# A change to a kernel

A Trainium2 kernel in raw Bass. Each change is traced through the code before it is run; then its result is given, and at the end why.

## The inputs

From the reference program:

~~~python
D_MODEL = 2048
BATCH = 1
SEQ = 256
DEPTH = 2
MIX_WIDTH = D_MODEL
MLSTM_WIDTH = MIX_WIDTH // 2
MLSTM_HEADS = 4
MLSTM_DV = MLSTM_WIDTH // MLSTM_HEADS
MLSTM_DK = MLSTM_DV // 2
MLSTM_CHUNK = 64
POOL_WIDTH = MIX_WIDTH - MLSTM_WIDTH
POOL_WINDOWS = (2, 4, 8, 16)
POOL_GROUP = POOL_WIDTH // len(POOL_WINDOWS)
EVEN_SIZES = (MLSTM_HEADS * MLSTM_DK, MLSTM_HEADS * MLSTM_DK, MLSTM_WIDTH, MLSTM_WIDTH, MLSTM_HEADS, MLSTM_HEADS, POOL_WIDTH)
EVEN_IN = sum(EVEN_SIZES)
GLA_HEADS = 4
GLA_DK_TOTAL = D_MODEL // 2
GLA_DV_TOTAL = D_MODEL
GLA_DK = GLA_DK_TOTAL // GLA_HEADS
GLA_DV = GLA_DV_TOTAL // GLA_HEADS
GLA_GATE_RANK = 16
GLA_TAU = 16.0
GLA_CHUNK = 32
ODD_SIZES = (GLA_DK_TOTAL, GLA_DK_TOTAL, GLA_DV_TOTAL, GLA_DV_TOTAL, GLA_GATE_RANK)
ODD_IN = sum(ODD_SIZES)
PEER_KEYS = 128
PEER_EXPERTS = PEER_KEYS * PEER_KEYS
PEER_HEADS = 8
PEER_QDIM = 256
PEER_HALF = PEER_QDIM // 2
PEER_TOPK = 16
PEER_BLOCK = 128
N_EVEN = (DEPTH + 1) // 2
N_ODD = DEPTH // 2
def setup_inputs(seed: int = 0) -> dict:
    key = jax.random.key(seed)
    ks = jax.random.split(key, 21)
    f32 = jnp.float32
    def nrm(k, shape, std):
        return jax.random.normal(k, shape, f32) * std
    def gain(k, shape):
        return 1.0 + 0.02 * jax.random.normal(k, shape, f32)
    return {
        'x': jax.random.normal(ks[0], (BATCH, SEQ, D_MODEL), f32),
        'e_norm': gain(ks[1], (N_EVEN, D_MODEL)),
        'e_w_in': nrm(ks[2], (N_EVEN, D_MODEL, EVEN_IN), D_MODEL ** -0.5),
        'e_b_igate': nrm(ks[3], (N_EVEN, MLSTM_HEADS), 0.1),
        'e_b_fgate': 3.0 + nrm(ks[4], (N_EVEN, MLSTM_HEADS), 0.5),
        'e_head_gain': gain(ks[5], (N_EVEN, MLSTM_WIDTH)),
        'e_w_pool': nrm(ks[6], (N_EVEN, len(POOL_WINDOWS), POOL_GROUP, POOL_GROUP), POOL_GROUP ** -0.5),
        'e_pool_scale': gain(ks[7], (N_EVEN, POOL_WIDTH)),
        'e_w_out': nrm(ks[8], (N_EVEN, MIX_WIDTH, D_MODEL), MIX_WIDTH ** -0.5),
        'o_norm': gain(ks[9], (N_ODD, D_MODEL)),
        'o_w_in': nrm(ks[10], (N_ODD, D_MODEL, ODD_IN), D_MODEL ** -0.5),
        'o_w_gate': nrm(ks[11], (N_ODD, GLA_GATE_RANK, GLA_DK_TOTAL), GLA_GATE_RANK ** -0.5),
        'o_b_gate': nrm(ks[12], (N_ODD, GLA_DK_TOTAL), 0.1),
        'o_head_gain': gain(ks[13], (N_ODD, GLA_DV_TOTAL)),
        'o_w_out': nrm(ks[14], (N_ODD, GLA_DV_TOTAL, D_MODEL), GLA_DV_TOTAL ** -0.5),
        'f_norm': gain(ks[15], (DEPTH, D_MODEL)),
        'f_w_q': nrm(ks[16], (DEPTH, D_MODEL, PEER_HEADS * PEER_QDIM), D_MODEL ** -0.5),
        'f_sub_keys': nrm(ks[17], (DEPTH, PEER_HEADS, 2, PEER_KEYS, PEER_HALF), PEER_HALF ** -0.5),
        'f_u': nrm(ks[18], (DEPTH, PEER_EXPERTS, D_MODEL), D_MODEL ** -0.5),
        'f_v': nrm(ks[19], (DEPTH, PEER_EXPERTS, D_MODEL), PEER_HEADS ** -0.5),
        'final_norm': gain(ks[20], (D_MODEL,)),
    }
def setup_inputs(seed=0):
    import zlib
    import numpy as np
    out = dict(_drawn_inputs(seed))
    spreads = {}
    factors = {'e_b_igate': 200.0, 'o_head_gain': 28.488, 'final_norm': 23.652}
    for name, (base, spread) in spreads.items():
        noise = np.random.default_rng([zlib.crc32(name.encode()), seed]).standard_normal(out[name].shape)
        drawn = base * np.exp(spread * noise) if base else spread * noise
        out[name] = jnp.asarray(drawn.astype(out[name].dtype))
    for name, factor in factors.items():
        out[name] = (out[name] * factor).astype(out[name].dtype)
    return out
~~~

## The kernel

This version passes the check below. Parts that the changes do not touch are left out, as marked.

~~~python
from contextlib import ExitStack
import concourse.bass as bass
import numpy as np
from concourse import mybir
F32 = mybir.dt.float32
F32R = mybir.dt.float32r
BF16 = mybir.dt.bfloat16
U32 = mybir.dt.uint32
ALU = mybir.AluOpType
ACT = mybir.ActivationFunctionType
AX = mybir.AxisListType
P = 128
D = 2048
T = 256
TB = T // P
KB = D // P
EPS = 1e-6
M_HEADS, M_DK, M_DV = 4, 128, 256
M_WIDTH = M_HEADS * M_DV
POOL_WINDOWS = (2, 4, 8, 16)
POOL_GROUP = 256
G_HEADS, G_DK, G_DV = 4, 256, 512
G_RANK = 16
G_TAU = 16.0
G_SUB = 16
N_KEYS = 128
HEADS = 8
TOPK = 16
ITEMS = TB * HEADS
# ... lines 30 to 36 stand in the diff
V_TURN = 8
SLAB = 1024
RING = 4
HELD = 3
NEG = -1e30
PHASES = [("qk", 0, 16), ("v", 0, 16), ("p", 0, 16), ("o", 0, 16), ("out", 0, 32), ("wq", 0, 32),
          ("u", 0, 256), ("vt", 0, 256),
          ("qk", 1, 32), ("r", 1, 32), ("v", 1, 32), ("out", 1, 32), ("wq", 1, 32),
          ("u", 1, 256), ("vt", 1, 256)]
SLAB0, _n = {}, 0
for _name, _layer, _k in PHASES:
    SLAB0[_name, _layer] = _n
    _n += _k
BLOCK0, _n = {}, 0
for _name, _layer, _k in PHASES:
    BLOCK0[_name, _layer] = _n
    if _name == "u":
        _n += DIRECT
    elif _name not in ("v", "vt", "out"):
# ... lines 56 to 68 left out
def decoder_kernel(nc, x_in, dense0, dense1, u0, u1, v_tab, keys, gains, last_gain, gates_in, w_pool, inv_count,
                   w_glow, w_gate, out):
    ctx = ExitStack()
    with ctx:
        def sb(name, shape, dt=F32):
            return ctx.enter_context(nc.sbuf_tensor(name, shape, dt))
        def S(name):
            return ctx.enter_context(nc.semaphore(name))
        spill = nc.dram_tensor("x_spill", (P, TB * D), F32).ap()
        big = sb("big", [P, 32768])
        act_hi_t = sb("act_hi_t", [P, KB, T], F32R)
        act_lo_t = sb("act_lo_t", [P, KB, T], F32R)
        ring_base = nc.sbuf_base
        w_raw = sb("w_raw", [P, RING, SLAB])
        w_lo = nc.alloc_sbuf_tensor_at("w_lo", [P, RING, SLAB], F32R, offset=ring_base)
        w_hi = sb("w_hi", [P, RING, SLAB], F32R)
        gain = sb("gain", [P, 128])
        gbias = sb("gbias", [P, 2])
        ones = sb("ones", [P, P])
        iota = sb("iota", [P, TOPK])
        iota2 = sb("iota2", [P, P, 2], BF16)
        ident = sb("ident", [P, P])
        zrow = sb("zrow", [1, P])
        epst = sb("epst", [P, 1])
        credit = sb("credit", [1, 2])
        tri01 = sb("tri01", [P, T])
# ... lines 95 to 112 stand in the diff
        s_gain = S("s_gain")
        s_consts = S("s_consts")
        s_spill = S("s_spill")
        s_reload = S("s_reload")
        s_keys = S("s_keys")
        s_out = S("s_out")
        s_hi = S("s_hi")
        s_lo = S("s_lo")
        s_used = S("s_used")
        s_evac = S("s_evac")
        s_vevac = S("s_vevac")
# ... lines 124 to 177 left out
        s_sc = S("s_sc")
        s_cvs = S("s_cvs")
        s_cexp = S("s_cexp")
        s_slots = S("s_slots")
        s_jt_ps = S("s_jt_ps")
        s_jt = S("s_jt")
        s_key1 = S("s_key1")
        s_hot1 = S("s_hot1")
        s_hot2 = S("s_hot2")
        s_hot_free = S("s_hot_free")
# ... lines 188 to 193 stand in the diff
        def at(o, n, k=None):
            a = big[:, o:o + n]
            return a if k is None else a.rearrange("p (k t) -> p k t", k=k)
        def pool_bank(j):
            return ps[:, (5, 6, 7, 2)[j // 2], T * (j % 2):T * (j % 2) + T]
        SCORES_AT, OUTPUTS_AT = (0, 1, 3, 5), (2, 4, 6, 7)
        V_BANKS = ((0, 1), (2, 7))
        O_BANK = 3
        def o_sum(h):
            return ps[:, 5 + h % 2, 0:T]
# ... lines 204 to 212 left out
        def bank(b, n=512, k=None):
            a = ps[:, b, 0:n]
            return a if k is None else a.rearrange("p (k t) -> p k t", k=k)
        def banks(b, nb):
            return ps[:, b:b + nb, :].rearrange("p b n -> p (b n)")
        G_NORM = [0, 16, 32, 48]
        G_EH, G_PS, G_OH, G_BG = 64, 72, 80, 96
# ... lines 220 to 229 left out
        def turned(j):
            b, o = j // 4 * 2, P * (j % 4)
            return ps[:, b:b + 2, o:o + P]
# ... lines 233 to 278 left out
        def _(pool):
# ... lines 280 to 318 left out
            pool.memset(credit[:, :], 0.0).then_inc(s_hot_free, 2)
            pool.wait_ge(s_hot_free, 2)
            pool.memset(credit[:, :], 0.0).then_inc(s_g, 4)
            pool.wait_ge(s_g, 4)
# ... lines 323 to 325 left out
            def whole(fill):
                for c in range(CHUNKS):
                    pool.wait_ge(s_alo, KB * fill + 2 * c + 2)
                    pool.tensor_tensor(at(HT + 512 * c, 512, 2), act_hi_t[:, 2 * c:2 * c + 2, :].bitcast(F32),
                                       act_lo_t[:, 2 * c:2 * c + 2, :].bitcast(F32), ALU.add).then_inc(s_h, 1)
# ... lines 331 to 333 left out
            pool.wait_ge(s_evac, BLOCK0["o", 0])
# ... lines 335 to 339 left out
            for g in range(4):
# ... lines 341 to 344 left out
                pool.tensor_tensor(pt, src, pt, ALU.subtract).then_inc(s_mixed, 1)
            def exponents():
# ... lines 347 to 350 left out
                pool.tensor_tensor(at(O_QE, 2048).rearrange("p (g t) -> p g t", t=G_SUB), b3,
                                   b3[:, :, mid:mid + 1].broadcast_to([P, 128, G_SUB]), ALU.subtract).then_inc(s_karg, 1)
                for g in range(T // G_SUB):
                    s0, n = g // G_PER * P, G_SUB * (g % G_PER + 1)
                    ref = G_SUB * g + mid
                    if g == 2:
                        for o, t in ((O_QX, P), (O_KX, 0)):
                            pool.tensor_tensor(at(o, 1024, 8), b8[:, :, t:t + P],
                                               b8[:, :, P - 1:P].broadcast_to([P, 8, P]), ALU.subtract).then_inc(s_karg, 1)
                    if g >= KE_BUFS:
                        pool.wait_ge(s_att_ps, att_count(g - KE_BUFS))
                    pool.tensor_tensor(ke_buf(g)[:, :, 0:n], b8[:, :, s0:s0 + n],
                                       b8[:, :, ref:ref + 1].broadcast_to([P, 8, n]), ALU.subtract).then_inc(s_karg, 1)
            for layer in range(2):
# ... lines 365 to 373 left out
                pool.memset(at(DIRECT * T, (N_KEYS - DIRECT) * T), 1.0).then_inc(s_ones, 1)
# ... lines 375 to 377 left out
                if layer == 1:
                    pool.wait_ge(s_used, SLAB0["vt", 1] + N_KEYS + RING)
# ... lines 380 to 386 left out
        def _(act):
            pending = [None]
            count = [0]
            def chain(ins):
                ins.then_inc(s_act, 1)
                count[0] += 1
                act.wait_ge(s_act, count[0])
            def hi(slot, n):
                act.wait_ge(s_landed[slot], (n // RING + 1) * 16 if isinstance(n, int) else (n - slot) * 4 + 16)
                act.activation(w_hi[:, slot, :], w_raw[:, slot, :], ACT.Copy).then_inc(s_hi, 1)
# ... lines 397 to 406 left out
            def stream(name, layer, nblocks, evac, after=None):
# ... lines 408 to 424 left out
                def last():
# ... lines 426 to 430 left out
            def block_to(name, layer, o, func=ACT.Copy, width=T, skip=0, scale=1.0, hi_part=None):
                n0 = SLAB0[name, layer]
                turnwise = [0]
                def evac(b):
                    if isinstance(b, int):
                        par = b % 2
                        dst = at(o + skip + b * width, T)
                    else:
                        par = 1 - turnwise[0] % 2
                        turnwise[0] += 1
                        dst = big[:, bass.ds(b * width + (o + skip), T)]
                    act.wait_ge(s_used, b * 2 + (n0 + 2))
                    act.activation(dst, bank(par, T), func, scale=scale).then_inc(s_evac, 1)
                return evac
            def v_groups(layer, ngroups, o, row):
                n0 = SLAB0["v", layer]
                for g in range(ngroups):
# ... lines 448 to 455 left out
                    def evac(g=g):
                        act.wait_ge(s_used, n0 + 8 * g + 8)
                        for tb in range(TB):
                            act.activation(at(o + row * tb + 512 * g, 512), bank(3 + 2 * (g % 2) + tb),
                                           ACT.Copy).then_inc(s_vevac, 1)
# ... lines 461 to 470 left out
            def deviation(k, tb):
                act.wait_ge(s_msum, TB * k + tb + 1)
                act.activation(root[:, tb:tb + 1], msum[:, tb:tb + 1], ACT.Sqrt, bias=epst[:, 0:1],
                               scale=1.0 / D).then_inc(s_root, 1)
# ... lines 475 to 481 left out
            def turned_hi(k):
                for j in range(KB):
                    if j % 4 == 0:
                        act.wait_ge(s_turned, TB * KB * k + KB + j + 4)
                    act.activation(act_hi_t[:, j, :].rearrange("p (b t) -> p b t", b=TB), turned(j), ACT.Copy,
                                   scale=gain[:, G_NORM[k] + j:G_NORM[k] + j + 1]).then_inc(s_ahi, 1)
# ... lines 488 to 505 left out
            def chunk_hi(c):
                act.activation(act_hi_t[:, 2 * c:2 * c + 2, :], at(HT + 512 * c, 512, 2), ACT.Copy).then_inc(s_ahi, 2)
            def even():
# ... lines 509 to 519 left out
                act.activation(rows(5), rows(1), ACT.Exp, scale=-1.0).then_inc(s_floor, 1)
# ... lines 521 to 530 left out
                def roots():
                    for c in range(2):
                        act.wait_ge(s_ssq_ps, c + 1)
                        act.activation(at(E_PE + 512 * c, 512), bank(3 + c), ACT.Sqrt, bias=epst[:, 0:1],
                                       scale=1.0 / M_DV).then_inc(s_hstd, 1)
                def pooled(tiles):
                    for j in tiles:
                        act.wait_ge(s_pool_ps, j // 2 * 2 + 2)
                        act.activation(at(HT + T * j, T), pool_bank(j), ACT.Copy,
                                       scale=gain[:, G_PS + j:G_PS + j + 1]).then_inc(s_pool_out, 1)
# ... lines 541 to 564 left out
            def odd():
                deviations(2)
                norm(2, SLAB0["qk", 1])
                def gl_copy():
                    act.wait_ge(s_gl_ps, 1)
                    act.activation(big[0:G_RANK, O_GLT:O_GLT + T], ps[0:G_RANK, 7, 0:T], ACT.Copy).then_inc(s_gl, 1)
                def o_root(h):
                    act.wait_ge(s_ssq_ps, 2 + h + 1)
                    act.activation(at(O_B + T * h, T), o_sum(h), ACT.Sqrt, bias=epst[:, 0:1],
                                   scale=1.0 / G_DV).then_inc(s_hstd, 1)
# ... lines 575 to 579 left out
                def k_exp(g):
                    if g == 2:
                        for o, sign in ((O_QX, 1.0), (O_KX, -1.0)):
                            act.wait_ge(s_karg, 4 if o == O_QX else 5)
                            act.activation(at(o, 1024), at(o, 1024), ACT.Exp, scale=sign / G_TAU).then_inc(s_kexp, 1)
# ... lines 585 to 587 left out
                    act.activation(ke, ke, ACT.Exp, scale=-1.0 / G_TAU).then_inc(s_kexp, 1)
                def q_exp():
                    act.wait_ge(s_karg, 1)
                    act.activation(at(O_QE, 2048), at(O_QE, 2048), ACT.Exp, scale=1.0 / G_TAU).then_inc(s_kexp, 1)
# ... lines 592 to 605 left out
                def v_evac(g):
                    act.wait_ge(s_used, SLAB0["v", 1] + 8 * g + 8)
                    for tb in range(TB):
                        act.activation(at(O_V + 2048 * tb + 512 * g, 512), bank(V_BANKS[g % 2][tb]),
                                       ACT.Copy).then_inc(s_vevac, 1)
                def o_evac(h):
                    act.wait_ge(s_o_ps, h + 1)
                    act.activation(at(O_KE + 1024 * h, 1024), banks(O_BANK, 2), ACT.Square).then_inc(s_osq, 1)
                    act.activation(at(HT + 1024 * h, 1024), banks(O_BANK, 2), ACT.Copy).then_inc(s_o, 1)
                act.wait_ge(s_evac, BLOCK0["out", 1])
# ... lines 616 to 640 left out
            def experts(layer):
# ... lines 642 to 645 left out
                def q_evac(b):
                    if isinstance(b, int):
                        par = b % 2
                    else:
                        par = 1 - q_turn[0] % 2
                        q_turn[0] += 1
                    act.wait_ge(s_used, b * 2 + (qbase + 2))
                    if not (isinstance(b, int) and b < 2 and layer == 0):
                        act.wait_ge(s_sc_ps, b + 16 * layer)
                    act.activation(at(K_QS + T * par, T), bank(par, T), ACT.Copy).then_inc(s_evac, 1)
                s_turn = [0]
                def sc_save(q):
                    if isinstance(q, int):
                        if q < 0:
                            return
                        par, head = q % 2, q // 2
                        act.wait_ge(s_sc_ps, 16 * layer + q + 2)
                        act.activation(sc[:, :, head, par, :], bank(2 + par, T, TB), ACT.Copy).then_inc(s_sc, 1)
                    else:
                        par = s_turn[0] % 2
                        s_turn[0] += 1
                        act.wait_ge(s_sc_ps, q + (16 * layer + 2))
                        src = big[:, bass.ds(q * P + K_SC, 2048 + P)]
                        dst = src.rearrange("p (a n) -> p a n", n=P)[:, 0:17:16, :]
                        act.activation(dst, bank(2 + par, T, TB), ACT.Copy).then_inc(s_sc, 1)
                stream("wq", layer, 16, q_evac, after=sc_save)
                ahead(SLAB0["u", layer])
                ubase = SLAB0["u", layer]
                def ge(b, par, first=False):
                    act.wait_ge(s_used, b * 2 + (ubase + 2))
                    dst = at(b * T, T) if isinstance(b, int) else big[:, bass.ds(b * T, T)]
                    act.activation(dst, bank(par, T), ACT.Gelu).then_inc(s_evac, 1)
                act.wait_ge(s_spill, 16 * PIECES * (layer + 1))
                ge(0, 0)
                for s in range(4):
                    hi(s, ubase + 4 + s)
                    if s % 2:
                        ge(s // 2 + 1, (s // 2 + 1) % 2)
                def u_turn(i):
                    for s in range(8):
                        hi(s % 4, i * 8 + (ubase + s))
                        if s % 2:
                            ge(i * 4 + (s // 2 - 1), (s // 2 + 1) % 2)
                with act.Fori(1, SC_FIRST - 1) as i:
                    u_turn(i)
                act.wait_ge(s_cvs, layer + 1)
                act.activation(cv[:, :, :], cv[:, :, :], ACT.Exp).then_inc(s_cexp, 1)
                u_turn(SC_FIRST - 1)
# ... lines 694 to 702 stand in the diff
                                ge(b, b % 2)
                            else:
                                inside(b, (s // 2 + 1) % 2)
                mix_turn(SC_FIRST)
                with act.Fori(SC_FIRST + 1, N_KEYS // 4) as i:
                    mix_turn(i)
                vbase = SLAB0["vt", layer]
# ... lines 710 to 717 stand in the diff
                c_hi(1, 1)
                inside(N_KEYS - 1, 1)
                hi(2, vbase + 2)
                hi(3, vbase + 3)
                def v_blocks(i, blocks):
                    for q in blocks:
                        hi(2 * q % 4, i * 2 * V_TURN + (vbase + 2 * q))
                        c_hi(i * V_TURN + q, q)
                        hi(2 * q % 4 + 1, i * 2 * V_TURN + (vbase + 2 * q + 1))
                v_blocks(0, range(2, V_TURN))
                act.wait_ge(s_mix, (N_KEYS - DIRECT) * (layer + 1))
                with act.Fori(1, N_KEYS // V_TURN - 1) as i:
                    v_blocks(i, range(V_TURN))
                i = N_KEYS // V_TURN - 1
                v_blocks(i, range(V_TURN - 4))
                for s in range(8):
                    hi(s % 4, vbase + 2 * N_KEYS - 8 + s)
                    if s < 4:
                        c_hi(N_KEYS - 4 + s, V_TURN - 4 + s)
# ... lines 737 to 743 left out
            for c in range(2):
                act.activation(at(F_OUT + D + 512 * c, 512), at(F_SCALED + 512 * c, 512), ACT.Copy,
                               scale=rroot[:, 1:2]).then_inc(s_fin_act, 1)
        @block.vector
        def _(dve):
            count = [0]
            def chain(ins):
                ins.then_inc(s_vec, 1)
                count[0] = count[0] + 1
                dve.wait_ge(s_vec, count[0])
            def lo(slot, n):
                dve.wait_ge(s_hi, n + 1)
                dve.tensor_tensor(w_lo[:, slot, :], w_raw[:, slot, :], w_hi[:, slot, :].bitcast(F32),
                                  ALU.subtract).then_inc(s_lo, 1)
            def ahead(n0):
                for s in range(RING):
                    lo(s, n0 + s)
# ... lines 761 to 771 left out
            def residual(layer):
                n0 = SLAB0["out", layer]
                for s in range(RING, 32):
                    lo(s % RING, n0 + s)
                    if s % 8 == 3:
                        g = s // 8 - 1
                        dve.wait_ge(s_used, n0 + 8 * g + 8)
                        for tb in range(TB):
                            dve.tensor_tensor(xs(tb, g), xs(tb, g), bank(OUT_BANKS[layer][g % 2][tb]),
                                              ALU.add).then_inc(s_xadd, 1)
                k = 2 * layer + 1
                for tb in range(TB):
# ... lines 784 to 787 left out
                    dve.tensor_tensor(xs(tb, 3), xs(tb, 3), bank(OUT_BANKS[layer][1][tb]), ALU.add).then_inc(s_xadd, 1)
                    deviation(k, tb)
            def deviation(k, tb):
                dve.wait_ge(s_square, 8 * k + (8 if tb else FIRST_DONE[k]))
                dve.tensor_reduce(msum[:, tb:tb + 1], ssq[:, 4 * tb:4 * tb + 4], AX.X, ALU.add).then_inc(s_msum, 1)
# ... lines 793 to 796 left out
                else:
                    chain(ins)
                    dve.tensor_scalar(diag[:, tb, :], ident[:, :], rroot[:, tb:tb + 1], None, ALU.mult).then_inc(s_diag, 1)
            def turned_lo(k, fill):
                for j in range(KB):
                    if j % 4 == 0:
                        dve.wait_ge(s_ahi, KB * fill + j + 4)
                    dve.scalar_tensor_tensor(out=act_lo_t[:, j, :].rearrange("p (b t) -> p b t", b=TB), in0=turned(j),
                                             scalar=gain[:, G_NORM[k] + j:G_NORM[k] + j + 1],
                                             in1=act_hi_t[:, j, :].bitcast(F32).rearrange("p (b t) -> p b t", b=TB),
                                             op0=ALU.mult, op1=ALU.subtract).then_inc(s_alo, 1)
# ... lines 808 to 811 left out
            def chunk_lo(fill, c):
                dve.wait_ge(s_ahi, KB * fill + 2 * c + 2)
                dve.tensor_tensor(act_lo_t[:, 2 * c:2 * c + 2, :], at(HT + 512 * c, 512, 2),
                                  act_hi_t[:, 2 * c:2 * c + 2, :].bitcast(F32), ALU.subtract).then_inc(s_alo, 2)
# ... lines 816 to 821 left out
            def even():
# ... lines 823 to 845 left out
                dve.tensor_tensor(rows(1), rows(0), rows(3), ALU.add).then_inc(s_rows, 1)
                v_groups(0, 2)
                ahead(SLAB0["p", 0])
                def masked(h):
                    dve.wait_ge(s_d_ps, h + 1)
                    dve.tensor_tensor(at(E_PE + 384 * h, 384), bank(3 + h % 2, 384), at(E_MASK, 384),
                                      ALU.add).then_inc(s_dm, 1)
                def weights(h):
# ... lines 854 to 856 left out
                    dve.scalar_tensor_tensor(out=pe_h, in0=bank(5 + h % 2, 384), scalar=M_DK ** -0.5, in1=pe_h,
                                             op0=ALU.mult, op1=ALU.mult).then_inc(s_s, 1)
                def output(h):
# ... lines 860 to 865 left out
                    dve.tensor_tensor(at(HT + 2048 + 512 * h, 512, 2), bank(7, 512, 2),
                                      stdv[:, :].unsqueeze(1).broadcast_to([P, 2, T]), ALU.mult).then_inc(s_hn, 1)
# ... lines 868 to 879 left out
                def gated(h):
                    dve.wait_ge(s_evac, BLOCK0["o", 0] + 2 * h + 2)
                    y = at(HT + 2048 + 512 * h, 512)
                    dve.tensor_tensor(y, y, at(E_SO + 512 * h, 512), ALU.mult).then_inc(s_y, 1)
# ... lines 884 to 902 left out
            def odd():
# ... lines 904 to 911 left out
                def magnitude():
                    biased(1)
                    dve.wait_ge(s_bias, 2)
                    dve.scalar_tensor_tensor(out=at(O_KE + 2048, 2048), in0=at(O_KE, 2048), scalar=-1.0,
                                             in1=at(O_KE, 2048), op0=ALU.mult, op1=ALU.max).then_inc(s_la, 1)
# ... lines 917 to 926 left out
                def q_mul():
                    dve.wait_ge(s_evac, BLOCK0["qk", 1] + 8)
                    dve.wait_ge(s_kexp, 1)
                    dve.scalar_tensor_tensor(out=at(O_QE, 2048), in0=at(O_QE, 2048), scalar=G_DK ** -0.5,
                                             in1=at(O_Q, 2048), op0=ALU.mult, op1=ALU.mult).then_inc(s_ke, 1)
                def k_mul(g):
                    if g == 2:
                        dve.wait_ge(s_kexp, 4)
                        dve.scalar_tensor_tensor(out=at(O_QX, 1024, 8), in0=at(O_QX, 1024, 8), scalar=G_DK ** -0.5,
                                                 in1=at(O_Q, 2048, 8)[:, :, P:T], op0=ALU.mult,
                                                 op1=ALU.mult).then_inc(s_ke, 1)
                        dve.wait_ge(s_kexp, 5)
                        dve.tensor_tensor(at(O_KX, 1024, 8), at(O_KX, 1024, 8), at(O_K, 2048, 8)[:, :, 0:P],
                                          ALU.mult).then_inc(s_ke, 1)
                    s0, n = g // G_PER * P, G_SUB * (g % G_PER + 1)
                    dve.wait_ge(s_evac, BLOCK0["r", 1])
                    dve.wait_ge(s_kexp, exp_count(g))
                    ke = ke_buf(g)[:, :, 0:n]
                    dve.tensor_tensor(ke, ke, at(O_K, 2048, 8)[:, :, s0:s0 + n], ALU.mult).then_inc(s_ke, 1)
                def causal():
                    dve.wait_ge(s_att_ps, T // G_SUB + 1)
                    for hp in range(2):
                        dve.tensor_tensor(at(O_ATT + 512 * hp, 512, 2), bank(3 + hp, 512, 2),
                                          tri01[:, :].unsqueeze(1).broadcast_to([P, 2, T]), ALU.mult).then_inc(s_att, 1)
                        dve.tensor_tensor(at(O_ATT + 1024 + 512 * hp, 512, 2)[:, :, P:T],
                                          bank(5 + hp, 512, 2)[:, :, P:T],
                                          tri01[:, 0:P].unsqueeze(1).broadcast_to([P, 2, P]), ALU.mult).then_inc(s_att, 1)
# ... lines 954 to 964 left out
                def head(h, half):
# ... lines 966 to 970 left out
                    for c in (2 * h + half,):
# ... lines 972 to 976 left out
                        dve.tensor_tensor(at(HT + 512 * c, 512), at(HT + 512 * c, 512), at(O_R + 512 * c, 512),
                                          ALU.mult).then_inc(s_y, 1)
# ... lines 979 to 1011 left out
            def topk_steps(i):
# ... lines 1013 to 1036 left out
                yield lambda: tk_chain(dve.tensor_tensor(
                    pick.rearrange("p (c k j) -> p c k j", c=2, j=TOPK),
                    pick.rearrange("p (c k j) -> p c k j", c=2, j=TOPK),
                    sif.rearrange("p (c j) -> p c j", c=2).unsqueeze(2).broadcast_to([P, 2, TOPK, TOPK]), ALU.mult))
                if isinstance(i, int):
                    de, dc = e12[:, :, i, :], cv[:, i, :]
                else:
                    de = e12[:, :, bass.ds(i, 1), :].rearrange("p c a k -> p c (a k)")
                    dc = cv[:, bass.ds(i, 1), :].rearrange("p a k -> p (a k)")
                yield lambda: tk_chain(dve.tensor_reduce(de, pick.rearrange("p (c k j) -> p c k j", c=2, j=TOPK), AX.X, ALU.add))
                yield lambda: tk_chain(dve.tensor_copy(dc, tv))
            def experts(layer):
                norm(2 * layer + 1, FILL["k", layer], SLAB0["wq", layer])
                ubase = SLAB0["u", layer]
                def topk_turn(item, n0, slabs):
# ... lines 1052 to 1055 left out
                    for s in slabs:
                        lo(s % 4, n0 + s)
# ... lines 1058 to 1061 left out
                with dve.Fori(1, 6) as i:
                    for s in range(RING):
                        lo(s, i * RING + (qbase + s))
                dve.wait_ge(s_sc, 16 * layer + 3)
                topk_turn(0, qbase + 24, range(8))
                ahead(ubase)
                dve.wait_ge(s_sc, 16 * (layer + 1) + 1)
                topk_turn(1, ubase, range(4, 8))
                with dve.Fori(1, ITEMS - 1) as i:
                    topk_turn(i + 1, i * 8 + ubase, range(8))
                chain(dve.tensor_copy(csum[:, :], cv[:, :, 0:1].rearrange("p i k -> p (i k)")))
                dve.tensor_tensor(cv[:, :, :], cv[:, :, :], csum[:, :].unsqueeze(2).broadcast_to([P, ITEMS, TOPK]),
                                  ALU.subtract).then_inc(s_cvs, 1)
                lo(0, ubase + 8 * (SC_FIRST - 1))
                lo(1, ubase + 8 * (SC_FIRST - 1) + 1)
                dve.wait_ge(s_cexp, layer + 1)
                chain(dve.tensor_reduce(csum[:, :], cv[:, :, :], AX.X, ALU.add))
# ... lines 1079 to 1141 stand in the diff
                    dve.wait_ge(s_chi, m + 1)
# ... lines 1143 to 1156 stand in the diff
                    for q in blocks:
                        lo(2 * q % 4, i * 2 * V_TURN + (vbase + 2 * q))
                        c_lo(i * V_TURN + q, i * V_TURN + (m0 + q), q)
                        lo(2 * q % 4 + 1, i * 2 * V_TURN + (vbase + 2 * q + 1))
                v_blocks(0, range(2, V_TURN))
                with dve.Fori(1, N_KEYS // V_TURN - 1) as i:
                    v_blocks(i, range(V_TURN))
                v_blocks(N_KEYS // V_TURN - 1, range(V_TURN - 4))
                for s in range(8):
                    lo(s % 4, vbase + 2 * N_KEYS - 8 + s)
                    if s < 4:
                        c_lo(N_KEYS - 4 + s, m0 + N_KEYS - 4 + s, V_TURN - 4 + s)
                dve.wait_ge(s_reload, 16 * PIECES * (layer + 1))
                k = 2 * layer + 2
                def add(n):
                    tb, c = BY_BANK[n]
                    if c < 2:
                        dve.wait_ge(s_used, vbase + 2 * N_KEYS - RING)
                    elif n < 7:
                        dve.wait_ge(s_ypart, 4 * layer + 1 + (n - 4) + 1)
                    else:
                        dve.wait_ge(s_used, vbase + 2 * N_KEYS)
                    dve.tensor_tensor(xs(tb, c), xs(tb, c), bank(2 * c + tb),
                                      ALU.add).then_inc(s_xadd, 1)
                for n in range(4):
                    add(n)
                if layer == 1:
                    dve.wait_ge(s_last_gain, 16)
                    dve.wait_ge(s_xadd, rows_added(k, 4))
                    for c in range(2):
                        dve.tensor_tensor(at(F_SCALED + 512 * c, 512), xs(1, c), at(F_GAIN + 512 * c, 512),
                                          ALU.mult).then_inc(s_scaled, 1)
                for n in range(4, 6):
                    add(n)
                deviation(k, 0)
                def finished(tb, c):
                    dve.scalar_tensor_tensor(out=at(F_OUT + D * tb + 512 * c, 512), in0=xs(tb, c),
                                             scalar=rroot[:, tb:tb + 1], in1=at(F_GAIN + 512 * c, 512),
                                             op0=ALU.mult, op1=ALU.mult).then_inc(s_fin, 1)
# ... lines 1196 to 1214 left out
        def _(pe):
# ... lines 1216 to 1229 left out
            def gemm(name, layer, nblocks, fill=None, between=None, strict=False):
                n0, b0 = SLAB0[name, layer], BLOCK0[name, layer]
                def blk(i, par, first=False):
                    if first and strict:
                        pe.wait_ge(s_evac, b0)
                    elif not (isinstance(i, int) and b0 + 2 * i + par < 2):
                        pe.wait_ge(s_evac, i * 2 + (b0 + par - 1))
# ... lines 1237 to 1306 left out
            def even():
# ... lines 1308 to 1319 left out
                def scores(h):
                    if h == 0:
                        pe.wait_ge(s_rows, 1)
                        pe.wait_ge(s_vevac, 4)
                        pe.wait_ge(s_evac, BLOCK0["p", 0])
# ... lines 1325 to 1337 left out
                def outputs(h):
# ... lines 1339 to 1351 left out
                    pe.matmul(ps[:, 2, T:2 * T], sel[:, h, 0:P], rows(5), start=True, stop=True).then_inc(s_num_ps, 1)
# ... lines 1353 to 1369 left out
                def blocks(name, beside):
                    b0, n0 = BLOCK0[name, 0], SLAB0[name, 0]
                    for b in range(8):
                        pe.wait_ge(s_evac, b0 + b - 1)
# ... lines 1374 to 1383 left out
            def odd():
                def low():
# ... lines 1386 to 1424 left out
                for b in range(KB):
                    pe.wait_ge(s_evac, BLOCK0["qk", 1] + b - 1)
# ... lines 1427 to 1431 left out
                for b in range(KB):
                    pe.wait_ge(s_evac, BLOCK0["r", 1] + b - 1)
# ... lines 1434 to 1459 left out
                pe.wait_ge(s_evac, BLOCK0["out", 1])
# ... lines 1461 to 1482 left out
            def experts(layer):
                pe.wait_ge(s_keys, 16 * (layer + 1))
                def key_scores(q, par=None):
                    par = q % 2 if par is None else par
                    pe.wait_ge(s_evac, q + (BLOCK0["wq", layer] + 1))
                    if not (isinstance(q, int) and q < 2):
                        pe.wait_ge(s_sc, q + 16 * layer)
                    rhs = at(K_KEYS + P * q, P) if isinstance(q, int) else big[:, bass.ds(q * P + K_KEYS, P)]
                    for tb in range(TB):
                        ins = pe.matmul(ps[:, 2 + par, P * tb:P * (tb + 1)], at(K_QS + T * par + P * tb, P), rhs,
# ... lines 1493 to 1495 left out
                ub, u0_ = BLOCK0["u", layer], SLAB0["u", layer]
                def u_turn(i, after=None):
                    for b in range(4):
                        pe.wait_ge(s_evac, i * 4 + (ub + b - 1))
# ... lines 1500 to 1504 left out
                def scatter_turn(i):
                    for b in range(4):
                        if isinstance(i, int) and b < 2:
                            pe.wait_ge(s_evac, ub + DIRECT + b - 1)
                        else:
                            pe.wait_ge(s_mix, i * 4 + ((N_KEYS - DIRECT) * layer + b - 1))
                        for half in range(2):
                            s = 2 * b + half
                            scatter(i, s)
                            half_block(s % 4, i * 8 + (u0_ + 8 * SC_FIRST + s), b % 2, half)
                def slots(s):
                    if s != 3:
                        return
                    pe.wait_ge(s_slots, layer + 1)
                    for c in range(2):
                        for tb in range(TB):
                            pe.transpose(ps[:, 3, T * c + P * tb:T * c + P * (tb + 1)],
                                         e12[:, c, HEADS * tb:HEADS * (tb + 1), :].rearrange("p h k -> p (h k)"),
                                         ident[:, :])
                    for tb in range(TB):
                        ins = pe.transpose(ps[:, 4, P * tb:P * (tb + 1)],
                                           cv[:, HEADS * tb:HEADS * (tb + 1), :].rearrange("p h k -> p (h k)"),
                                           ident[:, :])
# ... lines 1528 to 1542 stand in the diff
                u_turn(SC_FIRST - 1, slots)
                scatter_turn(0)
                with pe.Fori(1, SC_TURNS) as i:
                    scatter_turn(i)
                v0, m0 = SLAB0["vt", layer], N_KEYS * layer
                def v_piece(s, half, buf, tb, n, first=False):
                    t, c = slice(P * tb, P * (tb + 1)), slice(512 * n, 512 * (n + 1))
                    o = bank(4 * half + 2 * n + tb)
                    pe.matmul(o, act_lo_t[:, buf, t], w_hi[:, s % 4, c], start=first, stop=False, skip_group_check=True)
                    pe.matmul(o, act_hi_t[:, buf, t], w_lo[:, s % 4, c], start=False, stop=False, skip_group_check=True)
                    return pe.matmul(o, act_hi_t[:, buf, t], w_hi[:, s % 4, c], start=False, stop=False,
                                     skip_group_check=True)
                def v_blocks(i, blocks):
                    for q in blocks:
                        pe.wait_ge(s_clo, i * V_TURN + (m0 + q + 1))
                        first = isinstance(i, int) and i == 0 and q == 0
                        for half in range(2):
                            s = 2 * q + half
                            pe.wait_ge(s_lo, i * 2 * V_TURN + (v0 + s + 1))
                            if first and half:
                                pe.wait_ge(s_g, SC_TURNS * 4 * (layer + 1) + 4)
                            for n in (1, 0):
                                for tb in range(TB):
                                    if first and not half and n == 0:
                                        pe.wait_ge(s_mix, (N_KEYS - DIRECT) * (layer + 1) - 1 + tb)
# ... lines 1568 to 1570 left out
                with pe.Fori(1, N_KEYS // V_TURN - 1) as i:
                    v_blocks(i, range(V_TURN))
                v_blocks(N_KEYS // V_TURN - 1, range(V_TURN - 4))
                for s in range(8 - HELD):
                    if s < 4:
                        pe.wait_ge(s_clo, m0 + N_KEYS - 4 + s + 1)
                    pe.wait_ge(s_lo, v0 + 2 * N_KEYS - 8 + s + 1)
# ... lines 1578 to 1581 left out
                for tb in range(TB):
                    for n in range(2):
                        for s in range(8 - HELD, 8):
                            if tb == 0 and n == 0:
                                pe.wait_ge(s_lo, v0 + 2 * N_KEYS - 8 + s + 1)
# ... lines 1587 to 1648 left out
~~~

## The check

Each version is built for the chip and then run in the instruction-level simulator with its race detector on. The run must end, and the outputs must be finite and agree with the reference within bounds. A version can fail by a data race, a semaphore race, a deadlock, NaN or inf, wrong values, a read of memory that it has not written, or a refusal by the build. The simulator fills memory that was never written with NaN and refuses most reads of bytes that still belong to an earlier tile.

## Change 1, to the kernel above

~~~diff
--- before.py
+++ after.py
@@ -30,7 +30,7 @@
 DIRECT = N_KEYS // 2
 SC_TOKENS = 16
 SC_TURNS = T // SC_TOKENS
-WPARTS = 3
+WPARTS = 2
 PIECES = 8
 PIECE = KB * T // PIECES
 SC_FIRST = DIRECT // 4
@@ -95,18 +95,20 @@
         stdv_base = nc.sbuf_base
         stdv = sb("stdv", [P, T])
         diag = stdv[:, :].rearrange("p (b t) -> p b t", b=TB)
+        rstd = sb("rstd", [P, T])
+        e12 = sb("e12", [P, 2, ITEMS, TOPK])
+        cv = sb("cv", [P, ITEMS, TOPK])
+        csum = sb("csum", [P, ITEMS])
+        sb("hot_room", [P, 1008])
         key1 = nc.alloc_sbuf_tensor_at("key1", [P, 2, P, 2], BF16, offset=stdv_base)
-        rstd = sb("rstd", [P, T])
+        hot2 = nc.alloc_sbuf_tensor_at("hot2", [P, 2, 2, P], F32R, offset=stdv_base + 1024)
+        hot1 = nc.alloc_sbuf_tensor_at("hot1", [P, 2, 2, WPARTS, P], F32R, offset=stdv_base + 3072)
+        whole_w = nc.alloc_sbuf_tensor_at("whole_w", [P, 4, P], F32, offset=stdv_base + 7168)
+        assert nc.sbuf_base == stdv_base + 9216
         small = sb("small", [P, 16])
         ssq, msum, root, rroot = small[:, 0:8], small[:, 8:10], small[:, 10:12], small[:, 12:14]
-        e12_base = nc.sbuf_base
-        e12 = sb("e12", [P, 2, ITEMS, TOPK])
-        cv = sb("cv", [P, ITEMS, TOPK])
-        hot1 = nc.alloc_sbuf_tensor_at("hot1", [P, 2, WPARTS, P, 2], BF16, offset=e12_base)
-        hot2 = sb("hot2", [P, 2, P, 2], BF16)
-        csum = sb("csum", [P, ITEMS])
         jt = sb("jt", [P, 2, T], BF16)
-        jw = sb("jw", [P, T // 2, WPARTS, 2], BF16)
+        jw = sb("jw", [P, WPARTS, T], F32R)
         ps = ctx.enter_context(nc.psum_tensor("ps", [P, 8, 512], F32))
         s_x = [S(f"s_x{c}") for c in range(4)]
         s_landed = [S(f"s_landed{s}") for s in range(RING)]
@@ -188,6 +190,8 @@
         s_ones = S("s_ones")
         s_gelu = S("s_gelu")
         s_mix = S("s_mix")
+        s_part = S("s_part")
+        s_sum = S("s_sum")
         s_g = S("s_g")
         s_chi = S("s_chi")
         s_clo = S("s_clo")
@@ -694,9 +698,26 @@
                 def inside(b, par):
                     act.wait_ge(s_used, b * 2 + (ubase + 2))
                     act.activation(bank(par, T), bank(par, T), ACT.Gelu).then_inc(s_gelu, 1)
+                def weighted(i, s):
+                    act.wait_ge(s_key1, i * 8 + (8 * (SC_TURNS * layer - SC_FIRST) + s + 1))
+                    t0, b = i * SC_TOKENS + (2 * s - SC_FIRST * SC_TOKENS), s % 2
+                    for x in range(2):
+                        for c in range(WPARTS):
+                            w = jw[:, c, t0 + x:t0 + x + 1] if isinstance(i, int) else jw[:, c, bass.ds(t0 + x, 1)]
+                            ins = act.activation(hot1[:, b, x, c, :], key1[:, b, :, x], ACT.Copy, scale=w.bitcast(F32))
+                    ins.then_inc(s_hot1, 1)
+                def halves(n, k):
+                    act.wait_ge(s_hot_free, n * 2 + (SC_TURNS * 8 * layer + 2))
+                    act.wait_ge(s_g, n + (SC_TURNS * 4 * layer + 3))
+                    low = ps[:, 4 + 2 * (k % 2):6 + 2 * (k % 2), :].rearrange("p b (x c e) -> p (b x) c e", x=2, c=WPARTS)
+                    act.activation(whole_w[:, :, :], low[:, :, 1, :], ACT.Copy).then_inc(s_part, 1)
                 def mix_turn(i):
                     for s in range(8):
                         hi(s % 4, i * 8 + (ubase + s))
+                        n = i * 4 + (s // 2 - 1 - 4 * SC_FIRST)
+                        if s % 2 == 0 and not (isinstance(n, int) and n < 1):
+                            halves(n, (s // 2 - 2) % 4)
+                        weighted(i, s)
                         if s % 2:
                             b = i * 4 + (s // 2 - 1)
                             if isinstance(b, int) and b < DIRECT:
@@ -710,8 +731,11 @@
                 def c_hi(block_, buf):
                     src = at(block_ * T, T) if isinstance(block_, int) else big[:, bass.ds(block_ * T, T)]
                     act.activation(act_hi_t[:, buf, :], src, ACT.Copy).then_inc(s_chi, 1)
+                last = SC_TURNS * 4
                 hi(0, vbase)
+                halves(last - 1, 2)
                 hi(1, vbase + 1)
+                halves(last, 3)
                 act.wait_ge(s_g, SC_TURNS * 4 * (layer + 1) + 4)
                 act.wait_ge(s_used, vbase - 1)
                 c_hi(0, 0)
@@ -1079,63 +1103,65 @@
                 chain(dve.reciprocal(csum[:, :], csum[:, :]))
                 dve.tensor_tensor(cv[:, :, :], cv[:, :, :], csum[:, :].unsqueeze(2).broadcast_to([P, ITEMS, TOPK]),
                                   ALU.mult).then_inc(s_slots, 1)
-                for s in range(2, 8):
+                for s in range(2, 6):
                     lo(s % 4, ubase + 8 * (SC_FIRST - 1) + s)
                 dve.wait_ge(s_jt_ps, layer + 1)
                 dve.tensor_copy(jt[:, :, :].rearrange("p c t -> p (c t)"), bank(3))
                 chain(dve.tensor_copy(rstd[:, :], bank(4, T)))
-                pairs = rstd[:, :].rearrange("p (t x) -> p t x", x=2)
-                for c in range(WPARTS):
-                    chain(dve.tensor_copy(jw[:, :, c, :], pairs))
-                    if c < WPARTS - 1:
-                        chain(dve.tensor_tensor(pairs, pairs, jw[:, :, c, :], ALU.subtract))
+                chain(dve.tensor_copy(jw[:, 0, :], rstd[:, :]))
+                chain(dve.tensor_tensor(jw[:, 1, :], rstd[:, :], jw[:, 0, :].bitcast(F32), ALU.subtract))
                 done = SC_TURNS * layer
-                mixed0, spread0 = (N_KEYS - DIRECT) * layer, SC_TURNS * 4 * layer + 4
-                def spread(i, k, mixed):
-                    if not (isinstance(mixed, int) and mixed == mixed0):
-                        dve.wait_ge(s_mix, mixed)
-                    dve.wait_ge(s_hot_free, i * 8 + (done * 8 + 2 * (k + 1) + 2))
+                mixed0, spread0 = (N_KEYS - DIRECT) * layer, SC_TURNS * 4 * layer
+                def gathered(n, k):
+                    dve.wait_ge(s_part, n + spread0)
+                    halves = ps[:, 4 + 2 * (k % 2):6 + 2 * (k % 2), :].rearrange("p b (x c e) -> p (b x) c e", x=2, c=WPARTS)
+                    dve.tensor_tensor(whole_w[:, :, :], halves[:, :, 0, :], whole_w[:, :, :], ALU.add).then_inc(s_sum, 1)
+                def spread(n, mixed):
+                    if not (isinstance(mixed, int) and mixed == 0):
+                        dve.wait_ge(s_mix, mixed + mixed0)
+                    dve.wait_ge(s_sum, n + spread0)
                     grid = at(0, N_KEYS * T).rearrange("p (e t) -> p e t", t=T)
-                    t0 = i * SC_TOKENS + 4 * k
-                    dst = grid[:, :, t0:t0 + 4] if isinstance(i, int) else grid[:, :, bass.ds(t0, 4)]
-                    dve.tensor_tensor(dst, dst, bank(4 + k).rearrange("p (t e) -> p e t", t=4),
-                                      ALU.mult).then_inc(s_g, 1)
+                    t0 = n * 4 - 4
+                    dst = grid[:, :, t0:t0 + 4] if isinstance(n, int) else grid[:, :, bass.ds(t0, 4)]
+                    dve.tensor_tensor(dst, dst, whole_w[:, :, :].rearrange("p t e -> p e t"), ALU.mult).then_inc(s_g, 1)
                 def one_hots(i, s):
                     dve.wait_ge(s_hot_free, i * 8 + (done * 8 + s + 1))
-                    t0, p0, b = i * SC_TOKENS + 2 * s, i * (SC_TOKENS // 2) + s, s % 2
+                    t0, b = i * SC_TOKENS + 2 * s, s % 2
                     num = jt[:, :, t0:t0 + 2] if isinstance(i, int) else jt[:, :, bass.ds(t0, 2)]
-                    w = jw[:, p0:p0 + 1, :, :] if isinstance(i, int) else jw[:, bass.ds(p0, 1), :, :]
-                    w = w.rearrange("p a c x -> p (a c) x")
                     dve.tensor_tensor(key1[:, b, :, :], iota2[:, :, :], num[:, 0, :].unsqueeze(1).broadcast_to([P, P, 2]),
                                       ALU.is_equal).then_inc(s_key1, 1)
-                    dve.tensor_tensor(hot2[:, b, :, :], iota2[:, :, :], num[:, 1, :].unsqueeze(1).broadcast_to([P, P, 2]),
-                                      ALU.is_equal).then_inc(s_hot2, 1)
-                    dve.wait_ge(s_key1, i * 8 + (done * 8 + s + 1))
-                    dve.tensor_tensor(hot1[:, b, :, :, :],
-                                      key1[:, b, :, :].unsqueeze(1).broadcast_to([P, WPARTS, P, 2]),
-                                      w.unsqueeze(2).broadcast_to([P, WPARTS, P, 2]), ALU.mult).then_inc(s_hot1, 1)
-                def mix(b, par, spreads):
-                    dve.wait_ge(s_g, spreads)
-                    dve.wait_ge(s_gelu, b + ((N_KEYS - DIRECT) * layer - DIRECT + 1))
+                    dve.tensor_tensor(hot2[:, b, :, :], iota2[:, :, 0].unsqueeze(1).broadcast_to([P, 2, P]),
+                                      num[:, 1, :].unsqueeze(2).broadcast_to([P, 2, P]), ALU.is_equal).then_inc(s_hot2, 1)
+                def mix(n, par):
+                    dve.wait_ge(s_g, n + (spread0 + 3))
+                    dve.wait_ge(s_gelu, n + mixed0)
+                    b = n + (DIRECT - 1)
                     dst = at(b * T, T) if isinstance(b, int) else big[:, bass.ds(b * T, T)]
                     dve.tensor_tensor(dst, dst, bank(par, T), ALU.mult).then_inc(s_mix, 1)
                 def scatter_turn(i):
                     for s in range(8):
-                        if s % 2:
-                            b = i * 4 + (SC_FIRST * 4 + (s - 5) // 2)
-                            if not (isinstance(b, int) and b < DIRECT):
-                                mix(b, (s - 5) // 2 % 2, i * 4 + (spread0 - 2 + (s + 1) // 2))
+                        n = i * 4 + (s // 2 - 1)
+                        pair = not (isinstance(n, int) and n < 1)
+                        if s % 2 and pair:
+                            mix(n, s // 2 % 2)
                         lo(s % 4, i * 8 + (ubase + 8 * SC_FIRST + s))
-                        if s in (4, 6):
-                            spread(i, (s - 4) // 2, i * 4 + (mixed0 - 2 + s // 2))
-                        elif s in (0, 2) and not isinstance(i, int):
-                            spread(i - 1, s // 2 + 2, i * 4 + (mixed0 - 2 + s // 2))
-                        one_hots(i, s)
+                        if s % 2 == 0 and pair:
+                            gathered(n, (s // 2 - 2) % 4)
+                        if s % 2 and pair:
+                            spread(n, n)
+                        if s < 7:
+                            one_hots(i, s + 1)
+                        elif not (isinstance(i, int) and i == SC_TURNS - 1):
+                            one_hots(i + 1, 0)
+                one_hots(0, 0)
+                for s in range(6, 8):
+                    lo(s % 4, ubase + 8 * (SC_FIRST - 1) + s)
                 dve.wait_ge(s_evac, BLOCK0["u", layer] + DIRECT)
                 dve.wait_ge(s_ones, layer + 1)
                 scatter_turn(0)
-                with dve.Fori(1, SC_TURNS) as i:
+                with dve.Fori(1, SC_TURNS - 1) as i:
                     scatter_turn(i)
+                scatter_turn(SC_TURNS - 1)
                 vbase = SLAB0["vt", layer]
                 m0 = N_KEYS * layer
                 def c_lo(block_, m, buf):
@@ -1143,14 +1169,17 @@
                     src = at(block_ * T, T) if isinstance(block_, int) else big[:, bass.ds(block_ * T, T)]
                     dve.tensor_tensor(act_lo_t[:, buf, :], src, act_hi_t[:, buf, :].bitcast(F32),
                                       ALU.subtract).then_inc(s_clo, 1)
-                mix(N_KEYS - 2, 0, spread0 + SC_TURNS * 4 - 2)
+                last = SC_TURNS * 4
+                mix(last - 1, 0)
                 lo(0, vbase)
-                spread(SC_TURNS - 1, 2, mixed0 + N_KEYS - DIRECT - 1)
+                gathered(last - 1, 2)
+                spread(last - 1, last - 1)
                 lo(1, vbase + 1)
-                spread(SC_TURNS - 1, 3, mixed0 + N_KEYS - DIRECT - 1)
+                gathered(last, 3)
+                spread(last, last - 1)
                 c_lo(0, m0, 0)
                 c_lo(1, m0 + 1, 1)
-                mix(N_KEYS - 1, 1, spread0 + SC_TURNS * 4)
+                mix(last, 1)
                 lo(2, vbase + 2)
                 lo(3, vbase + 3)
                 def v_blocks(i, blocks):
@@ -1528,15 +1557,13 @@
                     ins.then_inc(s_jt_ps, 1)
                 def scatter(i, s):
                     done = SC_TURNS * layer
-                    if s % 2 == 0:
-                        pe.wait_ge(s_g, i * 4 + (done * 4 + s // 2 + 1))
+                    if s % 2 == 0 and not (isinstance(i, int) and layer == 0 and 4 * i + s // 2 < 2):
+                        pe.wait_ge(s_sum, i * 4 + (done * 4 + s // 2 - 1))
                     pe.wait_ge(s_hot2, i * 8 + (done * 8 + s + 1))
                     pe.wait_ge(s_hot1, i * 8 + (done * 8 + s + 1))
                     for x in range(2):
-                        t = 2 * (s % 2) + x
-                        for c in range(WPARTS):
-                            ins = pe.matmul(ps[:, 4 + s // 2, P * t:P * (t + 1)], hot2[:, s % 2, :, x],
-                                            hot1[:, s % 2, c, :, x], start=c == 0, stop=c == WPARTS - 1)
+                        ins = pe.matmul(ps[:, 4 + s % 4, T * x:T * (x + 1)], hot2[:, s % 2, x, :],
+                                        hot1[:, s % 2, x, :, :].rearrange("p c e -> p (c e)"), start=True, stop=True)
                     ins.then_inc(s_hot_free, 1)
                 with pe.Fori(0, SC_FIRST - 1) as i:
                     u_turn(i)
~~~

### Trace

1. The diff, in its order.
   - WPARTS goes from 3 to 2.
   - Allocation: `rstd`, `e12`, `cv`, `csum`, `hot_room` follow `stdv`. `key1`, `hot2`, `hot1`, `whole_w` overlay that span. `jw` becomes F32R `[P, 2, T]`.
   - Semaphores `s_part` and `s_sum` are new.
   - ACT: `weighted` builds `hot1` from `key1` and `jw`. `halves` copies PSUM banks 4-5 or 6-7 to `whole_w`. Both enter `mix_turn`, and two tail `halves` calls follow.
   - DVE: `jw` split in two, `gathered`, new `spread`, `one_hots`, `mix` and `scatter_turn`. `one_hots(0, 0)` is hoisted, and the last turn is peeled.
   - DVE tail: a `gathered` enters before each `spread`.
   - PE `scatter`: waits on `s_sum`, banks `4 + s % 4`, one F32R matmul per token.

2. Space. From `stdv_base`: `stdv` 1024, `rstd` to 2048, `e12` to 4096, `cv` to 5120, `csum` to 5184, `hot_room` 4032 to 9216, so the assert holds. `hot2` is 2·2·128·4 = 2048 (1024-3072), `hot1` 4096 (3072-7168), `whole_w` 2048 (7168-9216). Totals: `big` 131072 plus four 16384 buffers is 196608. The constants come to about 3744 with 32-byte padding, then 9216 + 64 + 1024 + 2048 = 12352. The sum is 212704. The Trainium skill's SBUF page gives about 208 KiB usable, about 212,800. It fits by about 100 bytes, given that padding.

3. Do the overlays destroy live data? `hot2` covers `rstd` and half of `e12`; `hot1` covers the rest of `e12`, plus `cv` and `csum`. PE transposes `e12` and `cv` before `s_jt_ps`, for which DVE waits. `rstd` is last read by the chained subtraction into `jw[:, 1, :]`, before `one_hots(0, 0)`. ACT writes `hot1` only after `s_key1`, which follows those. Closed.

4. PSUM pairing. Pair n (from 1) is scatter steps 2(n-1) and 2(n-1)+1. n = 1 uses banks 4, 5 and n = 2 uses banks 6, 7. `halves(n, (s // 2 - 2) % 4)` at i = 17, s = 0 gives n = 3, k = 2, so banks 4, 5: right. The tail has n = 63, k = 2 and n = 64, k = 3: right. PE writing pair n waits `s_sum` for n-2: at i = 1, s = 0 it waits for 3, where the pair is n = 5. That matches.

5. Can `whole_w` be overwritten early? `halves(n)` waits `s_g` at n + 3 in layer 0. The pool seeds 4 and each spread adds 1, so spread n-1 is done. `gathered` waits `s_part` n and `spread` waits `s_sum` n. `s_hot_free` at 2n + 2 covers both scatter steps of pair n. Closed.

6. Operands. `gathered` has one PSUM input and one SBUF input, which the PSUM page allows. The matmul takes F32R on both sides, each written under an F32R name: `hot1` by ACT, `hot2` by DVE. `scale=w.bitcast(F32)` is a `[P, 1]` pointer, and `turned_hi` already uses such a scale with Copy. In the loop its address comes from a register; the Trainium skill does not say whether the builder restricts that.

7. ACT now waits for DVE inside `mix_turn`, a new direction. Is there a cycle on the first trip? SC_FIRST = 64 // 4 = 16. First, the `ge` calls: `ge(0, 0)`, then `ge(1)` and `ge(2)`. `u_turn(i)` does `ge(i * 4 + (s // 2 - 1), ...)` for odd s, blocks 4i-1 to 4i+2. `u_turn(15)` ends with block 62. Block 63 falls to `mix_turn(16)`: at s = 1, `b = i * 4 + (s // 2 - 1)` = 63, below DIRECT, so `ge(63, 1)`.

8. The order within `mix_turn(16)` at s = 1 is `hi(1, ...)`, no `halves`, `weighted(16, 1)`, then the `if s % 2:` arm with `ge(63, 1)`. `weighted(16, 1)` begins with `act.wait_ge(s_key1, i * 8 + (8 * (SC_TURNS * layer - SC_FIRST) + s + 1))`. In layer 0 this is 128 - 128 + 1 + 1 = 2. ACT therefore cannot reach `ge(63, 1)` until `s_key1` is 2.

9. Who gives the second `s_key1`? DVE increments it once per `one_hots`. `one_hots(0, 0)` runs early and gives 1, which satisfies `weighted(16, 0)`. After two `lo` calls DVE reaches `dve.wait_ge(s_evac, BLOCK0["u", layer] + DIRECT)`. Only afterwards does `scatter_turn(0)` run, whose s = 0 trip calls `one_hots(0, 1)`, giving 2.

10. Could `s_evac` reach `BLOCK0["u", 0] + 64` without `ge(63)`? The table gives phase "u" exactly DIRECT = 64 counts, and each `ge` adds one. PE agrees: `scatter_turn` for b = 1 waits `ub + DIRECT + b - 1` = ub + 64 before reusing bank 1, block 63's bank. After block 62 the count stands at ub + 63. The wait needs `ge(63, 1)`.

11. So ACT sits at `s_key1 >= 2` and DVE at `s_evac >= ub + 64`, each holding back the other's increment. Before the change, DVE built `hot1` itself and ACT never waited on `s_key1`, so `ge(63)` went ahead. PE cannot break the cycle: it increments neither semaphore. The pool's printed lines increment neither. Only lines left out could add an increment, and BLOCK0's accounting leaves no room for one.

12. Does anything stall earlier? DVE's `lo` 2 to 5 of turn 15 need slabs 4 and 5, whose slots were freed by PE steps 0 and 1, before `slots` at s = 3. `s_jt_ps` then arrives, and `hi(0)` and `hi(1)` of turn 16 wait on slabs that PE consumes once DVE's `lo` 6 and 7 are done. Everything reaches the point in step 11.

13. Remaining places. The tail order is `halves(63)`, `halves(64)` on ACT against `gathered(63)`, `spread(63)`, `gathered(64)`, `spread(64)` on DVE, which agrees with the counts. PE's half 1 of the first value block waits `s_g` at 68, so banks 4-7 are free.

14. Weighing: bank pairing, overlays and buffer reuse hold. The cycle in steps 7 to 11 falls in the first scatter turn of layer 0 and does not depend on timing. A build refusal over the register-held scale or the tight space is a lesser possibility. The forecast is that the kernel stops with ACT and DVE waiting on each other.

Verdict before the run: it deadlocks (chance of passing: 4 in 100).

### Result

The version deadlocked.

~~~text
DeadlockException: Deadlock detected!
simulate(): machine quiescent with 52 timeline(s) still parked — deadlock:
  core 0 I-1256: parked on SemWait { wait: SyncWait { sync_type: semaphore, id: 179, ant_name: Some("s_key1"), wait_mode: sem_ge_imm, wait_value: Some(2), wait_reg: None }, receive_overhead_ns: 8 }
  core 0 I-14968: parked on SemWait { wait: SyncWait { sync_type: semaphore, id: 116, ant_name: Some("s_used"), wait_mode: sem_ge_reg, wait_value: None, wait_reg: Some("SP_tmp_118") }, receive_overhead_ns: 0 }
  core 0 I-4036: parked on SemWait { wait: SyncWait { sync_type: semaphore, id: 117, ant_name: Some("s_evac"), wait_mode: sem_ge_imm, wait_value: Some(104), wait_reg: None }, receive_overhead_ns: 11 }
[cut]
~~~

## Trying a fix

Steps 8 to 11 found it: I-1256 is ACT's `weighted(16, 1)` at `s_key1` 2; I-4036 is DVE's `s_evac` wait, 40 + DIRECT = 104. `ge(63, 1)` must precede that `weighted`, because one ACT reordering leaves DVE's guard intact. The message is cut.

~~~diff
--- before.py
+++ after.py
@@ -718,5 +718,4 @@
                         if s % 2 == 0 and not (isinstance(n, int) and n < 1):
                             halves(n, (s // 2 - 2) % 4)
-                        weighted(i, s)
                         if s % 2:
                             b = i * 4 + (s // 2 - 1)
@@ -725,4 +724,5 @@
                             else:
                                 inside(b, (s // 2 + 1) % 2)
+                        weighted(i, s)
                 mix_turn(SC_FIRST)
                 with act.Fori(SC_FIRST + 1, N_KEYS // 4) as i:
~~~

`ge(63, 1)` needs only the slabs of turn 15, which PE finishes after `one_hots(0, 0)`, so `s_evac` reaches 104 and `one_hots(0, 1)` follows. Later, each odd step's `inside` needs only PE's slab two steps back, whose one-hots already exist, so no new cycle appears. All counts and the space total stay. The remaining risk is a race or a wrong value that the deadlock hid, in the overlays or in left-out lines. Chance of passing: 82 in 100.

The patched version passed the check.

The pass confirms that `ge(63, 1)` ahead of `weighted(16, 1)` ends the deadlock; the patched version was not run on a chip. It is a cure: every wait stays. On every odd step `weighted` now follows `ge` or `inside`. "must precede" is too strong: DVE's `s_evac` wait could instead follow `one_hots(0, 1)`. The 40 rests on a left-out line of the BLOCK0 table.

## Why change 1 failed

A wait can pass only if no increment that it needs is queued behind it, directly or through another engine's wait. That follows from the code's counts and each engine's queue order. Before the change DVE built `hot1` itself, so ACT owed its last "u" count behind no wait on DVE's one-hots.

The Trainium skill's hang page lists an unsatisfiable set of semaphore waits as a cause of hangs, so a chip would hang too (not run).

The trace in hindsight. The forecast before the run was right, and steps 7 to 10 decided it.

Step 12 is false in "PE consumes once DVE's `lo` 6 and 7 are done": `hi(0)` and `hi(1)` of turn 16 read the slabs that refill slots 0 and 1, last held by slabs 4 and 5 of turn 15, so `lo` 4 and 5 are what matter. The finding is unaffected, though `ge(63, 1)` itself does need `lo` 6 and 7, which DVE reaches before its `s_evac` wait.

Step 10's table figure rests on the printed `_n += DIRECT`. The padding in step 2 was a guess. Since the failing version reached the simulator, the build accepted the space and the register-held scale. The patched version's pass found no fault in the overlays or the bank pairing.

To carry over. When a change makes one engine wait on another engine's product, list what the first engine still owes after that wait, on the first trip of a loop as on the later ones, and check that the producer does not wait for it, directly or through a third engine, before the increment that the wait needs.
